# A change to a kernel

A Trainium2 kernel in Tile. Each change is traced through the code before it is run; then its result is given, and at the end why.

## The inputs

From the reference program:

~~~python
D_MODEL = 1024
BATCH = 1
SEQ = 512
DEPTH = 1
D_MIX = D_MODEL
D_CONV = D_MIX // 2
D_ATTN = D_MIX - D_CONV
HEAD_DIM = 64
N_HEADS = D_ATTN // HEAD_DIM
CONV_KERNEL = 31
DILATED_BRANCHES = ((128, 1), (512, 4), (2048, 16))
ROPE_THETA = 10000.0
N_EXPERTS = 32
TOP_K = 4
D_FF = D_MODEL
SWIGLU_LIMIT = 7.0
SWIGLU_ALPHA = 1.702
EXPERT_BLOCK = 128
LN_EPS = 1e-5
DEEPNORM_ALPHA = float((2 * DEPTH) ** 0.25)
DEEPNORM_BETA = float((8 * DEPTH) ** -0.25)
D_IN_PROJ = 2 * D_CONV + 3 * D_ATTN
kernel_name = "hymba_conformer_dilated_moe_deepnorm"
_drawn_inputs = setup_inputs
def setup_inputs(seed: int = 0) -> dict:
    key = jax.random.key(seed)
    ks = jax.random.split(key, 24)
    def nrm(k, shape, scale):
        return jax.random.normal(k, shape, jnp.float32) * scale
    L = DEPTH
    w_in = nrm(ks[2], (L, D_MODEL, D_IN_PROJ), D_MODEL ** -0.5)
    v_scale = jnp.concatenate([jnp.ones((D_IN_PROJ - D_ATTN,), jnp.float32),
                               jnp.full((D_ATTN,), DEEPNORM_BETA, jnp.float32)])
    w_in = w_in * v_scale
    positions = jnp.broadcast_to(jnp.arange(SEQ, dtype=jnp.int32), (BATCH, SEQ))
    return {
        "x": nrm(ks[0], (BATCH, SEQ, D_MODEL), 1.0),
        "positions": positions,
        "w_in": w_in,
        "conv_w": nrm(ks[3], (L, CONV_KERNEL, D_CONV), CONV_KERNEL ** -0.5),
        "conv_b": nrm(ks[4], (L, D_CONV), 0.02),
        "conv_ln_g": 1.0 + nrm(ks[5], (L, D_CONV), 0.02),
        "conv_ln_b": nrm(ks[6], (L, D_CONV), 0.02),
        "conv_pw_w": nrm(ks[7], (L, D_CONV, D_CONV), D_CONV ** -0.5 * DEEPNORM_BETA),
        "conv_pw_b": nrm(ks[8], (L, D_CONV), 0.02),
        "w_out": nrm(ks[9], (L, D_MIX, D_MODEL), D_MIX ** -0.5 * DEEPNORM_BETA),
        "ln1_g": 1.0 + nrm(ks[10], (L, D_MODEL), 0.02),
        "ln1_b": nrm(ks[11], (L, D_MODEL), 0.02),
        "router_w": nrm(ks[12], (L, D_MODEL, N_EXPERTS), D_MODEL ** -0.5),
        "router_b": nrm(ks[13], (L, N_EXPERTS), 0.01),
        "exp_w_gate": nrm(ks[14], (L, N_EXPERTS, D_MODEL, D_FF), D_MODEL ** -0.5),
        "exp_b_gate": nrm(ks[15], (L, N_EXPERTS, D_FF), 0.02),
        "exp_w_up": nrm(ks[16], (L, N_EXPERTS, D_MODEL, D_FF), D_MODEL ** -0.5),
        "exp_b_up": nrm(ks[17], (L, N_EXPERTS, D_FF), 0.02),
        "exp_w_down": nrm(ks[18], (L, N_EXPERTS, D_FF, D_MODEL), D_FF ** -0.5 * DEEPNORM_BETA),
        "exp_b_down": nrm(ks[19], (L, N_EXPERTS, D_MODEL), 0.02),
        "ln2_g": 1.0 + nrm(ks[20], (L, D_MODEL), 0.02),
        "ln2_b": nrm(ks[21], (L, D_MODEL), 0.02),
    }
def setup_inputs(seed=0):
    import zlib
    import numpy as np
    out = dict(_drawn_inputs(seed))
    spreads = {}
    factors = {'conv_b': 6.098,
     'conv_ln_g': 4.778,
     'conv_ln_b': 8.0,
     'conv_pw_b': 4.698,
     'router_b': 2.929,
     'exp_b_gate': 8.0,
     'exp_b_up': 8.0,
     'exp_b_down': 6.497,
     'ln2_g': 2.95,
     'ln2_b': 2.748}
    for name, (base, spread) in spreads.items():
        noise = np.random.default_rng([zlib.crc32(name.encode()), seed]).standard_normal(out[name].shape)
        drawn = base * np.exp(spread * noise) if base else spread * noise
        out[name] = __import__('jax').numpy.asarray(drawn.astype(out[name].dtype))
    for name, factor in factors.items():
        out[name] = (out[name] * factor).astype(out[name].dtype)
    return out
~~~

## The kernel

This version passes the check below. Parts that the changes do not touch are left out, as marked.

~~~python
import math
from contextlib import ExitStack
import concourse.bass as bass
import concourse.tile as tile
from concourse import mybir
from concourse.bass import ds
from concourse._compat import with_exitstack
F32 = mybir.dt.float32
F32R = mybir.dt.float32r
BF = mybir.dt.bfloat16
I32 = mybir.dt.int32
U32 = mybir.dt.uint32
AF = mybir.ActivationFunctionType
OP = mybir.AluOpType
AX = mybir.AxisListType
T, D, H, E, NE, TOPK = 512, 1024, 8, 64, 32, 4
TT, KT = T // 128, D // 128
# ... lines 18 to 23 left out
NBLK = [3] + [4] * 5 + [3] * 7 + [2] * 15 + [1] * 4
TURNS = "32222422422242223331324231433211"
def plan():
    by = {n: [p for p in range(1, NE) if NBLK[p] == n] for n in (4, 3, 2, 1)}
    seq = [0] + [by[int(n)].pop(0) for n in TURNS[1:]]
    rows, n = [], 0
    for p in seq:
        if p == seq[-1]:
            n = -(-n // 4) * 4
        rows.append((p, [((n + b) // 4, (n + b) % 4) for b in range(NBLK[p])]))
        n = max(n + NBLK[p], 4)
    return rows, -(-n // 4)
C_ID, C_MASK, C_INVF, C_SGN, C_TRI, C_IOTA1, C_IOTA32 = 0, 128, 640, 641, 672, 800, 1312
C_QOFF, C_P1, C_EID, C_KEYC, C_KEYR, C_HI, C_CAP, C_HM, CN = 1344, 1345, 1346, 1347, 1348, 1380, 1384, 1416, 1418
def shape_constants():
# ... lines 39 to 57 left out
    c[:, C_CAP:C_CAP + 32] = 32 * np.array(NBLK)
    return c
CTAIL, JORD = 4, (4, 5, 6, 7, 0, 1, 2, 3)
BANKS = (2, 2, 2, 1, 1)
RANK0 = 3.0
LASTC = NE - 4
WARM0, WARM1 = 4, (2, 2, 7)
# ... lines 65 to 72 stand in the diff
            h03=30077.5, h10=-29940.7, h11=-29916.5, h12=-28628.2, h13=29953.8, h20=-30149.1, h21=-29999.6,
            h22=-30000.2, h23=-29732.5, h30=-30005.0, h31=-30148.1, h32=-29918.2, h33=-29997.2, id=-29884.0,
            job00=-29870.9, job01=-29934.3, job10=-30162.9, job11=-30158.7, job20=-28622.0, job21=-28565.6,
            job30=-29989.7, job31=30039.4, ld2=-28535.6, lw00=-28507.2, lw01=30072.0, lw02=30170.5, lw03=30256.5,
            lw10=-28498.7, lw11=-28513.4, lw12=-28452.9, lw13=30139.5, lw20=30234.5, lw30=30160.3, lx0=-30018.4,
            lx1=-29711.4, lx2=-29878.0, lx3=-29754.7, n0=30143.2, n1=30039.4, n2=30145.1, n3=-28663.3,
# ... lines 79 to 93 left out
class Plan:
# ... lines 95 to 103 left out
    def op(self, engs, dur, fn, r=(), w=(), tab=None, after=(), bufs=(), group=None):
        i = len(self.tasks)
        deps, used = set(a for a in after if not isinstance(a, str)), set(bufs)
        late = [a for a in after if isinstance(a, str)]
        for k in list(r) + list(w):
            if isinstance(k, Buf):
                used.add(k)
# ... lines 111 to 115 left out
        for k in r:
            if k not in w:
                self.readers.setdefault(k, []).append(i)
        used = [b for b in used if b.kind is not None]
        for b in used:
            b.users.append(i)
        durs = dur if isinstance(dur, tuple) else (dur,) * len(engs)
        self.tasks.append((engs, durs, fn, deps, late, used, tab, group or self.group))
        return i
    def links(self, named):
        n = len(self.tasks)
        self.preds = [set(t[3]) for t in self.tasks]
        for i, t in enumerate(self.tasks):
            for g in t[4]:
                self.preds[i].update(named[g])
        self.succ = [[] for _ in range(n)]
        for i in range(n):
            for p in self.preds[i]:
                self.succ[p].append(i)
        self.length = [None] * n
        for i in range(n):
            stack = [i]
            while stack:
                j = stack[-1]
                todo = [s for s in self.succ[j] if self.length[s] is None]
                if todo:
                    stack += todo
                else:
                    t = self.tasks[j]
                    self.length[j] = min(t[1]) + (1.0 if "D" in t[0] else 0.2) + max(
                        (self.length[s] for s in self.succ[j]), default=0.0)
                    stack.pop()
    def order(self, lags):
        tasks, n = self.tasks, len(self.tasks)
        rank = [self.length[i] - lags.get(tasks[i][7], 0.0) for i in range(n)]
        free = dict(P=0.0, V=0.0, A=0.0, G=0.0, D=1.7)
        at = {k: {j: 0.0 for j in range(len(v))} for k, v in self.kinds.items()}
        given, held, users, busy = {}, {}, {}, {}
# ... lines 154 to 163 left out
        while early:
            cand, least = [], 1e9
            for i, es in early.items():
                engs, durs, _, _, _, used, tab, _ = tasks[i]
                t0 = 0.0
                for b in used:
                    if b not in held:
                        a = at[b.kind]
                        if b.n != given.get(b.kind, 0) or not a:
                            t0 = None
                            break
                        t0 = max(t0, min(a.values()))
                if t0 is None:
                    continue
                o = None
                for x, e in enumerate(engs):
                    st = max(t0, free[e], es[x])
                    for b in used:
# ... lines 182 to 186 left out
                    if o is None or key < o[0]:
                        o = (key, st, e, st + durs[x])
                cand.append((o[1], i, o[2], o[3]))
# ... lines 190 to 192 left out
            used, tab = tasks[i][5:7]
# ... lines 194 to 196 left out
            free[e], eng[i], end[i] = fin, e, fin + (0.8 if e == "D" else 0.0)
            for b in used:
# ... lines 199 to 209 left out
            out.append((st, end[i], i, e, {b: held[b] for b in used}))
# ... lines 211 to 216 left out
    def run(self, lags):
        for _, _, i, e, places in self.order(lags):
# ... lines 219 to 222 left out
def tile_layer(ctx: ExitStack, tc: tile.TileContext, x, positions, w_in, conv_w, conv_b, conv_ln_g,
# ... lines 224 to 227 left out
    V, S, P, G, SP = nc.vector, nc.scalar, nc.tensor, nc.gpsimd, nc.sync
# ... lines 229 to 232 left out
    px = ctx.enter_context(tc.tile_pool(name="both", bufs=2))
# ... lines 234 to 240 left out
    def piece():
        i = turn.pop(0)
        turn.append(i)
        count[0] += 1
        return ring[i].rearrange("p (k a) f -> p k (a f)", a=2)
    def expert_loads(tag, e):
        def gu_piece(c):
            def f():
                ei = e()
                t = piece().rearrange("p (g k) f -> p g k f", g=2)
                for gu, src in enumerate((exp_w_gate, exp_w_up)):
# ... lines 252 to 265 left out
    def advance(used=1):
        freed[0] += used
        while stream and count[0] - freed[0] < size[0]:
            stream.pop(0)()
    cst = per.tile([128, CN], F32, name="cst")
    acc = per.tile([128, TT, D], F32, name="acc")
    aux = per.tile([128, TT, NE, 5], BF, name="aux")
    aux0 = per.tile([128, TT, 5], BF, name="aux0")
    Gf = per.tile([128, TT, NE], F32, name="Gf")
    identb = per.tile([128, 128], BF, name="identb")
    sel = per.tile([128, 48], F32, name="sel")
    top = per.tile([128, TT, 8], F32, name="top")
    hot4 = per.tile([128, TT, 4, NE], BF, name="hot4")
    tri = per.tile([128, 128], BF, name="tri")
    onesb = per.tile([128, 128], BF, name="onesb")
# ... lines 281 to 286 left out
    perm = per.tile([128, NE], BF, name="perm")
# ... lines 288 to 290 left out
    fp = fr.enter_context(tc.tile_pool(name="front", bufs=1))
    pb = fr.enter_context(tc.tile_pool(name="banks", bufs=1, space=PSUM))
    def tiles(n, name, shape, dt=F32):
# ... lines 294 to 310 left out
    def warm(t, n):
        for _ in range(n):
            P.matmul(t.rearrange("p (a c) -> p a c", a=4), onesb, onesb[:, None, :].to_broadcast([128, 4, 128]), start=True,
                     stop=True)
    class Late:
        def __init__(self, f):
            self.f, self.v = f, None
        def __call__(self):
            if self.v is None:
                self.v = self.f()
            return self.v
    C = [fp.tile([128, T], F32, name=f"c{i}") for i in range(12)]
# ... lines 323 to 325 left out
    at = [sum(BANKS[:i]) for i in range(6)]
    bankk = ("pu", "ps", "pt", "po", "cvb")
    kinds = dict(zip(bankk, (banks[at[i]:at[i + 1]] for i in range(5))))
    kinds.update(
        dg=tiles(3 if max(PTAPS) else 1, "dg", [128, 128]), wh=[px.tile([128, KT, 128], F32R, name="wh") for _ in range(2)],
        wl=[px.tile([128, KT, 128], F32R, name="wl") for _ in range(2)], sg=tiles(2, "sg", [128, T]), psb=C[0:2], kt=C[2:3],
        qr=C[3:5] + [acc[:, 2, 0:T]], gt=[acc[:, 2, T:D], acc[:, 3, T:D]],
        vt=[a.rearrange("p (a t) -> p a t", a=TT) for a in (C[5], C[6], acc[:, 3, 0:T])], s3=C[7:9],
        s2=[a[:, 0:384] for a in C[9:11]], s0=[a[:, 384:T] for a in C[9:11]], s1=[C[11][:, 0:256], C[11][:, 256:T]],
        st=tiles(16, "st", [128, 4]), kz=kzs, lst=tiles(4, "lst", [128, 20]), zn=[Late(lambda i=i: zns()[:, i]) for i in range(2)])
    pl = Plan(kinds, bankk)
    op, buf = pl.op, pl.buf
    def dma(nbytes, dst, src, r=(), w=(), **kw):
        return op("D", max(0.45, nbytes / 359e3), lambda e: SP.dma_start(dst() if callable(dst) else dst, src), r, w, **kw)
# ... lines 340 to 343 left out
    def rk(i, c=None):
        return [("ring", i, j) for j in range(4)] if c is None else [("ring", i, c)]
    def load_win(i, c0, parts):
        for j in range(parts):
            pl.group = f"lw{i}{j}"
            n = 512 // parts
            cs = slice(j * n, (j + 1) * n)
            dma(4096 * n * 128 // 128 * 8 // 8, ring[i][:, :, cs],
                w_in[0, :, c0 + j * n:c0 + (j + 1) * n].rearrange("(k p) f -> p k f", p=128),
                w=rk(i) if parts == 1 else rk(i, j))
# ... lines 354 to 356 left out
    for tt in range(TT):
# ... lines 358 to 361 left out
    cw = buf("sg")
    dma(62000, lambda: cw.t[0:KW], conv_w[0], w=[(cw, 0)], bufs=[cw])
    for i, v in enumerate((conv_b, conv_ln_g, conv_ln_b, conv_pw_b)):
# ... lines 365 to 375 left out
    def x_trans(tt, hf):
# ... lines 377 to 384 left out
        xts.append(op("P", 0.75, f, [("acc", tt), "id"], [b]))
        copy(512, lambda: xh[ix], bv, [b], [("xh", tt, hf)])
        op("V", 0.6, lambda e: V.tensor_tensor(xl[ix], bv(), xh[ix].bitcast(F32), OP.subtract),
           [b, ("xh", tt, hf)], [("xl", tt, hf)])
    for tt in range(TT):
# ... lines 390 to 402 left out
        V.tensor_scalar(kk, kk, MAGIC, None, op0=OP.subtract)
# ... lines 404 to 408 left out
    op("V", 0.6, lambda e: V.scalar_tensor_tensor(cosT, ang, -1.0, ang, op0=OP.mult, op1=OP.max), [], ["ang"])
    op("A", 0.61, lambda e: S.activation(cosT, cosT, AF.Sin, bias=hpi[:, 0:1], scale=-1.0), [], ["ang"], tab="sin")
    op("V", 0.4, lambda e: V.tensor_scalar(sinT, sinT, cst[:, C_SGN:C_SGN + 1], None, op0=OP.mult), ["cst"], ["kk"])
# ... lines 412 to 426 left out
    last_pass, conv_last, RING = [], {}, dict(gt=0, a=1, k=2, q=3, v=0)
    def unit(n, c, pairs=False):
        pl.group = f"u_{n}{c}"
        wh, wl, b = buf("wh"), buf("wl"), buf("pu")
# ... lines 431 to 437 left out
        for n_, o, sr in cuts:
            copy(n_, (lambda o: lambda: o(wh.t))(o), (lambda sr: lambda: sr)(sr), rk(RING[n], c), [wh], after=order_u[0])
            order_u[0] = [len(pl.tasks) - 1]
            op("VG", (0.07 + n_ / 960, 0.15 + n_ / 475), (lambda o, sr: lambda e: (V if e == "V" else G).tensor_tensor(
                o(wl.t), sr, o(wh.t).bitcast(F32), OP.subtract))(o, sr), rk(RING[n], c) + [wh], [wl])
        cuts = 2 if c == 0 and n in ("gt", "a") else 1
        for h in range(cuts):
            ts, tts = slice(h * T // cuts, (h + 1) * T // cuts), range(h * TT // cuts, (h + 1) * TT // cuts)
            for pas, (w, xx, nm) in enumerate(((wh, xh, "xh"), (wl, xh, "xh"), (wh, xl, "xl"))):
# ... lines 447 to 451 left out
                last_pass.append(order_u[1][0])
        pl.group = f"r_{n}{c}"
        return b
    def conv(c):
# ... lines 456 to 484 left out
                op("V", 0.663, (lambda j: lambda e: V.scalar_tensor_tensor(
                    b.t, u[:, c, j:j + T], cT[:, c, j:j + 1], b.t, op0=OP.mult, op1=OP.add))(j), [("u", c), "cT"], [b])
        cvs.append(op("V", 0.6, lambda e: V.tensor_tensor(cv[:, c], cv[:, c], b.t, OP.add), [b], [k]))
    def glu(c):
        g, sg = unit("gt", c), buf("sg")
        op("A", 0.48, lambda e: S.activation(sg.t, g.t, AF.Tanh, scale=0.5), [g], [sg], tab="exp")
        a = unit("a", c)
        op("V", 0.6, lambda e: V.scalar_tensor_tensor(u[:, c, PADW:PADW + T], sg.t, 1.0, a.t, op0=OP.add, op1=OP.mult),
           [sg, a], [("u", c)])
# ... lines 494 to 505 left out
    def again(name, shape=(128, T), dt=F32R):
        return Late(lambda: fp.tile(list(shape), dt, name=name))
    uh = again("u", (128, 4, PADW + T))
    ah = {k: (lambda k=k: uh()[:, k, 0:T]) for k in range(4)}
    clp = [Late(lambda: px.tile([128, 2, T], F32R, name="wh")) for _ in range(2)]
# ... lines 511 to 514 left out
    wl2 = [Late(lambda i=i: wpool.tile([128, KT, 512], F32R, name=f"wt{i}")) for i in range(2)]
# ... lines 516 to 518 left out
    def pair(c):
        kb, ksw, t1, kz = unit("k", c, True), buf("sg"), buf("kt"), buf("kz")
        rope(kb, ksw)
        op("V", 0.6, lambda e: V.tensor_tensor(t1.t, kb.t, cosT, OP.mult), ["ang", kb], [t1])
# ... lines 523 to 525 left out
                V.tensor_scalar(kz.t[:, h], t1.t, cst[:, C_HM + h:C_HM + h + 1], None, op0=OP.mult) if e == "V" else
                S.activation(kz.t[:, h], t1.t, AF.Copy, scale=cst[:, C_HM + h:C_HM + h + 1])))(h), [t1, "cst"], [(kz, h)],
               bufs=[kz], after=xts)
        qb, qsw, qr = unit("q", c, True), buf("sg"), buf("qr")
        rope(qb, qsw)
        op("V", 0.6, lambda e: V.tensor_tensor(qr.t, qb.t, cosT, OP.mult), ["ang", qb], [qr], after=xts)
        sbuf_tt(lambda: qr.t, lambda: qr.t, lambda: qsw.t, OP.add, [(qsw, 4)], [qr], bufs=[qsw])
        vb, vT, vt, vp = unit("v", c), buf("sg"), buf("vt"), buf("pt")
# ... lines 534 to 540 left out
        def head(tt, h):
# ... lines 542 to 544 left out
            b, s, st, pt, pp = buf("ps"), buf(f"s{tt}"), buf("st"), buf("pt"), buf("psb")
            scores.append(op("P", max(n / 600, 0.32), lambda e: P.matmul(b.t[:, 0:n], qr.t[:, tt * 128:n], kz.t[:, h, 0:n], start=True,
                                                              stop=True), [qr, (kz, h)], [b], bufs=[kz]))
            op("V", 0.07 + n / 960, lambda e: V.tensor_tensor_reduce(
                out=s.t, in0=b.t[:, 0:n], in1=mask, scale=-0.125, scalar=3e38, op0=OP.add, op1=OP.min,
                accum_out=st.t[:, 0:1]), [b, "cst"], [s, st])
# ... lines 551 to 565 left out
            pvs.append(op("P", (0.05 if h else 0.22) * (tt + 1), pv, [pp, vt], [(po, h, tt)], bufs=[po]))
        for tt in range(TT):
# ... lines 568 to 573 left out
                op("V", 0.2, (lambda ts: lambda e: V.tensor_tensor(al[7]()[:, ts], po.t[:, ts], ah[7]()[:, ts].bitcast(F32),
                                                                   OP.subtract))(ts), r + [("ah", 7, tt)], [("al", 7, tt)],
                   bufs=[po])
# ... lines 577 to 580 left out
    def conv_tail():
# ... lines 582 to 592 left out
            op("V", 0.6, (lambda c: lambda e: V.tensor_tensor(cv[:, c], cv[:, c], pm.t, OP.subtract))(c), [pm], [("cv", c)])
# ... lines 594 to 603 left out
        for o in range(4):
# ... lines 605 to 608 left out
            pws.append(op("P", 3.41, f, rk(1) + [("u", c) for c in range(4)], [b]))
# ... lines 610 to 617 left out
    lastpv = pvs[-1]
    pl.group = "ld2"
    for tt in range(TT):
        dma(524288, acc[:, tt], x[0, tt * 128:(tt + 1) * 128, :], w=[("acc", tt)], after=pvs + cvs)
    for hf, i in ((0, 2), (1, 3)):
        dma(2097152, ring[i], w_out[0, :, hf * 512:(hf + 1) * 512].rearrange("(k p) f -> p k f", p=128), w=rk(i))
# ... lines 624 to 631 stand in the diff
        if k < 7:
            src = cv[:, k] if k < 4 else attT[:, k - 4]
            ix = copy(512, (lambda k: lambda: ah[k]())(k), (lambda src: lambda: src)(src),
                      [("cv", k) if k < 4 else ("att", k - 4)], [("ah", k)], after=pws if k < 4 else pvs), op(
                "VG", (0.6, 1.25), (lambda k, src: lambda e: (V if e == "V" else G).tensor_tensor(
                    al[k](), src, ah[k]().bitcast(F32), OP.subtract))(k, src),
                [("ah", k), ("cv", k) if k < 4 else ("att", k - 4)], [("al", k)], after=last_pass if k < 4 else pvs)
            (csp if k < 4 else asp).extend(ix)
        for hf in range(2):
            pl.group = f"w{k}{hf}"
            w = ring[2 + hf][:, k]
            copy(512, (lambda k, hf: lambda: wh2[k, hf]())(k, hf), (lambda w: lambda: w)(w), rk(2 + hf),
                 [("wh", k, hf)], after=pvs if k > 5 and hf else last_pass)
            op("VG", (0.6, 1.25), (lambda k, hf, w: lambda e: (V if e == "V" else G).tensor_tensor(
                wl2[hf]()[:, k], w, wh2[k, hf]().bitcast(F32), OP.subtract))(k, hf, w), rk(2 + hf) + [("wh", k, hf)],
               [("wl", k, hf)], after=last_pass if hf == 0 else pws)
# ... lines 648 to 650 left out
    ndone = dict(after=last_pass)
    kinds["zt"] = [again(f"c{8 + i}", (128, 4, 128), F32) for i in range(4)]
    for i, v in enumerate((ln1_g, ln1_b)):
        dma(524288, lnps[i], bc(v, D), w=[("ln", i)], after=pvs)
# ... lines 655 to 658 left out
    for gu, src in enumerate((exp_b_gate, exp_b_up)):
# ... lines 660 to 662 left out
    gwb, pgt = buf("sg"), buf("pt")
    gw = lambda: gwb.t.rearrange("p (k a e) -> p k a e", k=KT, a=2)
    op("P", 0.05, lambda e: P.transpose(pgt.t[:, 0:16], gb.t[0:16, 0:128], ident[0:16, 0:16]), [gb, "id"], [(pgt, 0)],
       bufs=[pgt], after=[lastpv])
    op("A", 0.07, lambda e: S.activation(gbT.t[:, 0:16], pgt.t[:, 0:16], AF.Copy), [(pgt, 0)], [gbT], bufs=[pgt])
    for a in range(2):
        op("V", 0.34, (lambda a: lambda e: V.tensor_tensor(
            gw()[:, :, a], rwn, gbT.t[:, a * 8:a * 8 + 8][:, :, None].to_broadcast([128, KT, NE]), OP.mult))(a), ["ang", gbT], [(gwb, a)],
           bufs=[gwb], after=[lastpv])
    gsb = buf("sg")
# ... lines 673 to 678 left out
       bufs=[pgt])
# ... lines 680 to 689 left out
    mg = lambda: bfs_()[:, 0].rearrange("p (t a e) -> p t a e", t=TT, a=4)
    def bias_parts(gu):
# ... lines 692 to 694 left out
        op("A", 0.95, lambda e: S.activation(bT_()[:, gu], t0(), AF.Copy), r, w)
        op("VG", (1.14, 2.3), lambda e: (V if e == "V" else G).tensor_tensor(t0(), t0(), bT_()[:, gu], OP.subtract), w, r)
        for j in (1, 2):
            rr = slice(j * 32, (j + 1) * 32)
            op("A", 0.95, (lambda rr: lambda e: S.activation(bT_()[rr, gu], t0()[rr], AF.Copy))(rr), r, w)
        op("VG", (1.14, 2.3), lambda e: (V if e == "V" else G).tensor_tensor(
            t0()[64:96], t0()[64:96], bT_()[64:96, gu], OP.subtract), w, r)
        op("A", 0.95, lambda e: S.activation(bT_()[64:96, gu], t0()[64:96], AF.Copy), r, w)
    for gu in range(2):
        bias_parts(gu)
    def job(tt, hf, lst):
# ... lines 706 to 708 left out
        order = JORD
        for i, k in enumerate(order):
# ... lines 711 to 714 left out
            op("P", 0.645, f, [("wl", k, hf), ("wh", k, hf)] + ([("ah", 7, tt), ("al", 7, tt)] if k == 7 else
                                                             [("ah", k), ("al", k)]), [b])
        c = slice(hf * 512, (hf + 1) * 512)
        op("V", 0.6, lambda e: V.scalar_tensor_tensor(acc[:, tt, c], acc[:, tt, c], ALPHA, b.t, op0=OP.mult, op1=OP.add),
           [b, ("acc", tt)], [("z", tt, hf)])
# ... lines 720 to 736 left out
    lgb, lsts = buf("ps"), [buf("lst") for _ in range(TT)]
    for hf in range(2):
        for tt in range(TT):
            job(tt, hf, lsts[tt])
    for tt in range(TT):
# ... lines 742 to 751 left out
        def choose(e, lst=lst, lg=lg, tt=tt):
# ... lines 753 to 760 left out
            V.tensor_tensor(hot4[:, tt], cst[:, None, C_IOTA32:C_IOTA32 + NE].to_broadcast([128, 4, NE]),
                            f4[:, :, None].to_broadcast([128, 4, NE]), OP.is_equal)
# ... lines 763 to 780 left out
        stores.append(("x1d", tt))
# ... lines 782 to 785 left out
        for tt in range(TT):
# ... lines 787 to 790 left out
    op("V", 0.1, lambda e: V.scalar_tensor_tensor(rk0, pr0.t[:, 0:TT], 1.0, mg()[:, :, 0, 0], op0=OP.add, op1=OP.mult),
       [pr0], ["rk0"])
# ... lines 793 to 795 left out
    held = {0: [("wl", k, 0) for k in range(8)], 1: [("wl", k, 1) for k in range(8)], 4: [("wh", k, 0) for k in range(8)],
            5: [("wh", k, 1) for k in range(6)] + [(a, 7, t) for a in ("ah", "al") for t in range(TT)]}
    for n, i in enumerate(turn[0:6]):
# ... lines 799 to 802 left out
        op("D", 5.85, load, [], rk(i) + ["turn"] + held.get(i, []))
# ... lines 804 to 813 left out
    bT, bfs = bT_(), bfs_()
    MG, mrep = (bfs[:, i].rearrange("p (t a e) -> p t a e", t=TT, a=4) for i in range(2))
    MGT = bfs[:, 2].rearrange("p (t c) -> p t c", t=TT)
# ... lines 817 to 821 left out
    mw = mo.enter_context(tc.tile_pool(name="mw", bufs=2, reuse_waits="tile"))
    gd = mo.enter_context(tc.tile_pool(name="gd", bufs=4, space=PSUM, reuse_waits="tile"))
    cb = mo.enter_context(tc.tile_pool(name="cb", bufs=3, space=PSUM, reuse_waits="tile"))
    sl = mo.enter_context(tc.tile_pool(name="sl", bufs=1, space=PSUM, reuse_waits="tile"))
    iota1 = cst[:, C_IOTA1:C_IOTA1 + T]
    rows32 = mw.tile([128, 4, 128], BF, name="rows32", bufs=1)
    def hot(members, rank):
        oh = mw.tile([128, TT, 128], BF, name="oh")
        used = sum(m[2] for m in members)
        if used < 4:
            V.memset(oh[:, :, used * 32:128], 0.0)
        for p, r0, nr, b0 in members:
            for tt in range(TT):
                V.tensor_scalar(oh[:, tt, r0 * 32:(r0 + nr) * 32], iota1[:, b0 * 32:(b0 + nr) * 32], rank(p, tt), None,
                                op0=OP.is_equal)
        return oh
    def by_slot(members, oh, auxp, ps, cols):
        for p, r0, nr, b0 in members:
            for tt in range(TT):
                for r in range(r0, r0 + nr):
                    P.matmul(ps[r * 32:(r + 1) * 32, cols], oh[:, tt, r * 32:(r + 1) * 32], auxp(p, tt)[:, cols],
                             start=(tt == 0), stop=(tt == TT - 1))
    def by_row(used, ss, ps, cols):
        for r in range(used):
            P.matmul(ps[:, 8 + 5 * r + cols.start:8 + 5 * r + cols.stop], rows32[:, r], ss[:, cols], start=True, stop=True)
        return ps[:, 8:28].rearrange("p (r j) -> p r j", j=5)[:, 0:used, cols]
    def gather(st, sv):
        used, tk = st["used"], st["tk"]
        V.tensor_reduce(tk[:, 4:4 + used], sv, axis=AX.X, op=OP.add)
        V.tensor_scalar(tk[:, 4:4 + used], tk[:, 4:4 + used], 4.0, cst[:, C_QOFF:C_QOFF + 1], op0=OP.mult, op1=OP.add)
        idx = mw.tile([128, 4], I32, name="idx", bufs=3)
        V.tensor_scalar(idx[:, 0:used], tk[:, 4:4 + used], 0.0, None, op0=OP.max)
        xg = mw.tile([128, 4, 256], F32, name="xg")
        for r in range(used):
            G.indirect_dma_start(out=xg[:, r], out_offset=None, in_=x1d[:, :],
                                 in_offset=bass.IndirectOffsetOnAxis(ap=idx[:, r:r + 1], axis=0))
# ... lines 858 to 864 stand in the diff
        return ss, tk
    TOK, GATE, ALL = slice(0, 2), slice(2, 5), slice(0, 5)
    def slots(members, rank, auxp, pool=(sl, "sl")):
        oh = hot(members, rank)
        yield None
        used = sum(m[2] for m in members)
        n = used * 32
        ps = pool[0].tile([128, 512], F32, name=pool[1])
        by_slot(members, oh, auxp, ps, ALL)
        ss, tk = slot_tiles(used)
        V.tensor_copy(ss[0:n, 0:5], ps[0:n, 0:5])
        V.tensor_reduce(tk[0:n, 0:1], ps[0:n, TOK], axis=AX.X, op=OP.add)
        yield None
        st = dict(tk=tk, used=used)
        sv = by_row(used, ss, ps, ALL)
        gather(st, sv[:, :, TOK])
        V.tensor_reduce(tk[:, 8:8 + used], sv[:, :, GATE], axis=AX.X, op=OP.add)
        yield st
    def xpose(st, rows=None):
        if "xT" not in st:
            st["xT"] = mw.tile([128, 4, 8, 32], F32, name="xTg")
        n = rows or slice(0, st["used"])
        V.transpose(st["xT"][:, n].rearrange("p r b t -> p (r b t)"),
                    st["xg"][:, n].rearrange("p r (b c k) -> p (r b) k c", b=4, k=2))
# ... lines 889 to 895 stand in the diff
        V.tensor_scalar(um.rearrange("p (h k c) -> p h k c", h=2, k=4), up, LIMIT, -LIMIT, op0=OP.min, op1=OP.max)
        V.scalar_tensor_tensor(um, um, 1.0, gm, op0=OP.add, op1=OP.mult)
        V.scalar_tensor_tensor(um, um, st["tk"][:, 8 + r:9 + r], sg, op0=OP.mult, op1=OP.mult)
        V.transpose(st["hT"][:, r].rearrange("p b t -> p (b t)"), um)
    def expert(tag, rows, sel, tick, pool=(gd, "gd"), small=lambda: None, keep=False):
        ps = [pool[0].tile([128, 2, 256], F32, name=pool[1]) for _ in rows]
        bv = bT.rearrange("p g (h q j) -> p g h q j", h=2, q=4)
        for c in range(4):
            w = got[tag, "gu", c].rearrange("p g k (h q j) -> p k g h q j", h=2, q=4)
            for i, (st, r) in enumerate(rows):
                if c == 0:
                    for q in range(4):
                        P.matmul(ps[i][q * 32:(q + 1) * 32], sel[0:96], bv[:, :, :, q], start=True, stop=False)
                for k in range(2):
                    for q in range(4):
                        P.matmul(ps[i][q * 32:(q + 1) * 32], st["xT"][:, r, c * 2 + k], w[:, k, :, :, q], start=False,
# ... lines 912 to 914 left out
                if c == 3:
                    swiglu(st, r, ps[i])
# ... lines 917 to 919 left out
        while i < len(rows):
            st, r = rows[i]
            if r % 2 == 0 and i + 1 < len(rows) and rows[i + 1] [0] is st:
                units.append((st, r, 2))
                i += 2
            else:
                units.append((st, r, 1))
                i += 1
        ds_ = [pool[0].tile([128, 512], F32, name=pool[1]) for _ in units]
        for c in range(2):
            w = got[tag, "dn", c].rearrange("p k (b q c) -> p k q b c", b=4, q=4)
            for u_, (st, r, n) in enumerate(units):
                d = ds_[u_]
                for k in range(4):
                    kw = dict(start=(c == 0 and k == 0), stop=(c == 1 and k == 3))
                    for j in range(4):
                        if n == 2:
                            P.matmul(d[j * 32:(j + 1) * 32], st["hT"][:, r + j % 2, c * 4 + k],
                                     w[:, k, 2 * (j // 2):2 * (j // 2) + 2], **kw)
                        else:
                            P.matmul(d[j * 32:(j + 1) * 32, 0:256], st["hT"][:, r, c * 4 + k], w[:, k, j], **kw)
            advance()
            tick(4 + c)
        if keep:
# ... lines 944 to 951 stand in the diff
                  for j in range(1024 // w)]
            for o, a in oa:
# ... lines 954 to 972 stand in the diff
        for b, (g, r) in enumerate(rows):
            if members[g] and members[g][-1][0] == p:
                q_, r0, nr, b0 = members[g][-1]
                members[g][-1] = (p, r0, nr + 1, b0)
            else:
                members[g].append((p, r, 1, b))
    def place_expert(p):
        reg = []
        def f():
            if not reg:
                reg.append(SP.value_load(eidi[0:1, p:p + 1], min_val=0, max_val=NE - 1) if p else 0)
            return ds(reg[0], 1)
        return f
    places = {p: place_expert(p) for p, rows in order[1:]}
    for p, rows in order[1:]:
        stream += expert_loads(p, places[p])
    first_place = places[order[1][0]]
    def last_load():
# ... lines 991 to 993 left out
        for i, a in enumerate((ln2_g, ln2_b)):
            SP.dma_start(t[0:1, 2 + i], bass.AP(tensor=a.tensor, offset=a.offset, ap=[[0, 1], [1, D]]))
    stream.insert(len(stream) - 6 * (NE - 1 - LASTC) - 6, last_load)
    GS, combs = {}, []
    def begin(i):
        return [(g, s_) for g in range(len(GS), last_group(i) + 1)
                for s_ in [slots(members[g], lambda p, tt: rk1[:, tt, p:p + 1], lambda p, tt: aux[:, tt, p])]
                if next(s_, 0) is None]
    def middle(new):
        for g, s_ in new:
# ... lines 1004 to 1017 stand in the diff
        return order[min(i, NE - 1)][1][-1][0]
    assert members[0] == [(0, 0, NBLK[0], 0)]
    n0 = NBLK[0] * 32
    oh0 = hot(members[0], lambda p, tt: rk0[:, tt:tt + 1])
    ps0 = gd.tile([128, 512], F32, name="gd")
    by_slot(members[0], oh0, lambda p, tt: aux0[:, tt], ps0, TOK)
    for r in range(4):
        V.tensor_copy(rows32[:, r].rearrange("p (q t) -> p q t", q=4),
                      identb[:, None, r * 32:(r + 1) * 32].to_broadcast([128, 4, 32]))
# ... lines 1027 to 1033 stand in the diff
    selr = mw.tile([128, NE, 32], BF, name="selr", bufs=1)
    key = mw.tile([128, 3 * NE], F32, name="key", bufs=1)
    rank = mw.tile([128, 2], F32, name="rank", bufs=1)
    eidb = mw.tile([128, 1], BF, name="eidb", bufs=1)
    bd = bfs[:, 3, 0:128].rearrange("p (a e) -> p a e", a=4)
    mp = bfs[:, 3, 128:256].rearrange("p (t e) -> p t e", t=TT)
    for tt in range(TT):
# ... lines 1041 to 1043 left out
    for tt in range(TT):
        P.matmul(pc[:, 0:NE], onesb, MG[:, tt, 0], start=(tt == 0), stop=(tt == TT - 1))
    warm(wm, WARM1[0])
    for tt in range(TT):
# ... lines 1048 to 1054 left out
    V.tensor_scalar(perm, cst[:, C_IOTA32:C_IOTA32 + NE], rank[:, 1:2], None, op0=OP.is_equal)
# ... lines 1056 to 1063 left out
    g4 = mw.tile([128, D], F32, name="hT")[:, 0:T].rearrange("p (t k e) -> p t k e", t=TT, k=4)
# ... lines 1065 to 1067 left out
    V.tensor_reduce(sm, ex, axis=AX.X, op=OP.add)
# ... lines 1069 to 1074 left out
    xpose(GS[0], slice(0, 1))
    V.tensor_tensor(g4[:, :, 0], Gf, MG[:, :, 1], OP.subtract)
    V.tensor_copy(MG[:, :, 2], g4[:, :, 0])
    xpose(GS[0], slice(1, 2))
    V.tensor_tensor(MG[:, :, 3], g4[:, :, 0], MG[:, :, 2], OP.subtract)
    xpose(GS[0], slice(2, 3))
# ... lines 1081 to 1084 left out
    def setup():
        ptb = cb.tile([128, TT, 128], BF, name="cb")
        for tt in range(TT):
# ... lines 1088 to 1091 left out
        yield
        pp = cb.tile([128, TT, 4, NE], F32, name="cb")
        for tt in range(TT):
# ... lines 1095 to 1098 left out
        V.tensor_reduce(tk0[:, 8:8 + NBLK[0]], by_row(NBLK[0], ss0, ps0, GATE), axis=AX.X, op=OP.add)
        yield
        pr = cb.tile([128, TT, NE], F32, name="cb")
        for tt in range(TT):
# ... lines 1103 to 1105 left out
        V.scalar_tensor_tensor(rk1, pr, 1.0, mp, op0=OP.add, op1=OP.mult)
        b = begin(LOOK)
        yield
        middle(b)
        yield
        finish(b)
        V.tensor_copy(selr, perm[:, :, None].to_broadcast([128, NE, 32]))
        for tt in range(TT):
            S.activation(acc[:, tt], acc[:, tt], AF.Copy, scale=ALPHA)
        yield
    def add_bias():
        t = got["last"]
        GT = mw.tile([128, T], F32, name="cg")
        ps = cb.tile([128, 512], F32, name="cb")
        for tt in range(TT):
            P.transpose(ps[0:NE, tt * 128:(tt + 1) * 128], Gf[:, tt], ident)
        V.tensor_copy(GT[0:NE], ps[0:NE])
        bdp = t[0:NE, 0].rearrange("p (b q c) -> p q b c", b=4, q=4)
        yield
        for tt in range(TT):
            for hf in range(2):
                ps = cb.tile([128, 512], F32, name="cb")
                P.matmul(ps, GT[0:NE, tt * 128:(tt + 1) * 128], bdp[:, 2 * hf:2 * hf + 2], start=True, stop=True)
                c = slice(hf * 512, (hf + 1) * 512)
                V.tensor_tensor(acc[:, tt, c], acc[:, tt, c], ps, OP.add)
            yield
        for i in range(4):
            c = slice(i % 2 * 512, (i % 2 + 1) * 512)
            ps = cb.tile([128, 512], F32, name="cb")
            P.matmul(ps, one1, t[0:1, 2 + i // 2, c], start=True, stop=True)
            S.activation(t[:, i // 2, c], ps, AF.Copy)
            if i % 2:
                yield
    eps2 = mw.tile([128, 1], F32, name="eps2", bufs=1)
    V.memset(eps2, EPS)
    one1 = mw.tile([1, 128], F32, name="one1", bufs=1)
    V.memset(one1, 1.0)
    cap = cst[:, C_CAP:C_CAP + NE]
    ov = mw.tile([128, 4, NE], F32, name="ov", bufs=1)
    nit = mw.tile([1, 1], I32, name="nit", bufs=1)
    def overflow():
        pcs = cb.tile([128, 512], F32, name="cb")
        for tt in range(TT):
            P.matmul(pcs[:, 0:NE], onesb, mp[:, tt], start=(tt == 0), stop=(tt == TT - 1))
        V.tensor_tensor(ov[:, 0], pcs[:, 0:NE], cap, OP.subtract)
        V.tensor_scalar(ov[:, 1], ov[:, 0], 0.0, None, op0=OP.is_gt)
        for r in range(1, 4):
            V.scalar_tensor_tensor(ov[:, 1], ov[:, 0], 128.0 * r, ov[:, 1], op0=OP.is_gt, op1=OP.add)
        V.tensor_copy(ov[:, 2], ov[:, 1])
        for sft in (1, 2, 4, 8, 16):
            V.tensor_copy(ov[:, 3], ov[:, 2])
            V.tensor_tensor(ov[:, 2, sft:NE], ov[:, 3, sft:NE], ov[:, 3, 0:NE - sft], OP.add)
        V.tensor_tensor(ov[:, 1], ov[:, 2], ov[:, 1], OP.subtract)
        V.tensor_copy(nit, ov[0:1, 2, NE - 1:NE])
        yield
    def rounds():
        n_it = nc.values_load(nit[0:1, 0:1], min_val=0, max_val=64)
        ctr = mw.tile([128, 1], F32, name="ctr", bufs=1)
        V.memset(ctr, 0.0)
        with tc.For_i(0, n_it, 1):
            se = mw.tile([128, 4, NE], F32, name="se", bufs=1)
# ... lines 1167 to 1171 left out
            lr = mw.tile([128, 16], F32, name="lr", bufs=1)
            V.tensor_reduce(lr[:, 0:1], se[:, 1], axis=AX.X, op=OP.add)
            t3 = mw.tile([128, 5, NE], F32, name="t3", bufs=1)
            ax = mw.tile([128, TT, 5], BF, name="ax", bufs=1)
            axf = mw.tile([128, TT, 5], F32, name="axf", bufs=1)
# ... lines 1177 to 1186 left out
            sel = mw.tile([128, 32], BF, name="sel", bufs=1)
            V.tensor_copy(sel, lr[:, 1:2].to_broadcast([128, 32]))
            V.tensor_tensor(se[0:1, 3], eidf, se[0:1, 0], OP.mult)
            V.tensor_reduce(lr[0:1, 2:3], se[0:1, 3], axis=AX.X, op=OP.add)
            ei = mw.tile([1, 1], I32, name="ei", bufs=1)
            V.tensor_copy(ei, lr[0:1, 2:3])
# ... lines 1193 to 1203 stand in the diff
            last_rows()
    def stats(z):
        st = mw.tile([128, 16], F32, name="lst", bufs=4)
        for hf in range(2):
            V.bn_stats(st[:, hf * 6:hf * 6 + 6], z[:, hf * 512:(hf + 1) * 512])
        V.bn_aggr(st[:, 12:14], st[:, 0:12])
        S.activation(st[:, 14:15], st[:, 13:14], AF.Sqrt, bias=eps2)
        return st
    def outputs():
# ... lines 1213 to 1215 left out
        zn = [None] * TT
        for tt in range(TT + 1):
            if tt < TT:
                st = stats(acc[:, tt])
                V.reciprocal(st[:, 14:15], st[:, 14:15])
                V.tensor_scalar(st[:, 15:16], st[:, 12:13], st[:, 14:15], -1.0, op0=OP.mult, op1=OP.mult)
# ... lines 1222 to 1228 stand in the diff
                SP.dma_start(out[0, (tt - 1) * 128:tt * 128, :], o)
            yield
        ps = cb.tile([128, 512], F32, name="cb")
        for q in range(4):
            for tt in range(TT):
                P.matmul(ps[q * 32:(q + 1) * 32, 0:256], ohl[:, tt], acc[:, tt, q * 256:(q + 1) * 256], start=(tt == 0),
                         stop=(tt == TT - 1))
        S.activation(zl, ps[:, 0:256], AF.Copy)
# ... lines 1237 to 1239 left out
        yield
    def quarter(t, q):
        return t[q * 32:(q + 1) * 32].rearrange("p (b q c) -> p q b c", b=4, q=4)[:, q]
    def last_rows():
        V.tensor_tensor(zl, zl, dl[:, 0:256], OP.add)
        st = mw.tile([128, 16], F32, name="lst", bufs=4)
        V.bn_stats(st[:, 0:6], zl)
        ps = cb.tile([128, 512], F32, name="cb")
        for r in range(4):
            P.matmul(ps[:, r * 6:r * 6 + 6], quarters[:, r], st[:, 0:6], start=True, stop=True)
        V.bn_aggr(st[:, 12:14], ps[:, 0:24])
# ... lines 1251 to 1258 left out
    done = 0
    first = setup()
    new = []
    for i, (p, rows) in enumerate(order):
        def tick(c):
# ... lines 1264 to 1270 stand in the diff
            if c == 4:
# ... lines 1272 to 1288 stand in the diff
    ohl = mw.tile([128, TT, 32], F32, name="ohl", bufs=1)
    for tt in range(TT):
        V.tensor_scalar(ohl[:, tt], iota1[:, 0:32], rk1[:, tt, pl_:pl_ + 1], None, op0=OP.is_equal)
    tf = mw.tile([128, 2], F32, name="tf", bufs=1)
    ti = mw.tile([128, 1], I32, name="ti", bufs=1)
    V.tensor_scalar(tf[0:32, 0:1], gl["tk"][0:32, 0:1], 0.0, 2.0 * T, op0=OP.is_equal, op1=OP.mult)
    V.scalar_tensor_tensor(ti[0:32], gl["tk"][0:32, 0:1], -1.0, tf[0:32, 0:1], op0=OP.add, op1=OP.add)
# ... lines 1296 to 1298 left out
    def tick(c):
        if c == 4:
            ready_x(ngrp - 1)
        for _ in range(ENDC[c]):
            fill()
        for _ in range(ENDO[c]):
            next(outs, 0)
# ... lines 1306 to 1318 left out
def kernel(**inputs):
# ... lines 1320 to 1324 left out
    def give(name, a):
        arrays[f"in_{name}_dram"] = a
        args.append(nc.dram_tensor(f"in_{name}_dram", a.shape, mybir.dt.from_np(a.dtype), kind="ExternalInput").ap())
# ... lines 1328 to 1330 left out
    args.append(nc.dram_tensor("out_0_dram", (1, T, D), F32, kind="ExternalOutput").ap())
# ... lines 1332 to 1335 left out
~~~

## The check

Each version is built for the chip and then run in the instruction-level simulator with its race detector on. The run must end, and the outputs must be finite and agree with the reference within bounds. A version can fail by a data race, a semaphore race, a deadlock, NaN or inf, wrong values, a read of memory that it has not written, or a refusal by the build. The simulator fills memory that was never written with NaN and refuses most reads of bytes that still belong to an earlier tile. Tile gives a tile its slot at its first write; tiles of one tag take their slots in the order in which the code first writes them, while other ready work may be reordered; a deadlock over slots is found when the kernel is built.

## Change 1, to the kernel above

~~~diff
--- before.py
+++ after.py
@@ -65,8 +65,8 @@
 WARM2 = (0, 0, 0, 14, 0, 0)
 XBANKS = ("pu", "pu", "ps", "ps", "pt", "pt", "pu", "pu")
 LOOK = 2
-FILLS = (1, 1, 1, 1, 1, 1)
-ENDC, ENDO = (20, 20, 20, 20, 0, 0), (0, 3, 2, 6, 0, 0)
+FILLS = {False: (1, 1, 0, 3, 0, 1), True: (2, 2, 0, 1, 0, 1)}
+ENDC, ENDO = (99, 99, 99, 99, 0, 0), (0, 3, 2, 6, 0, 0)
 PTAPS, GTAPS = (0,) * 4, (8,) * 4
 LAGS = dict(V=1.0, bias=-28556.5, c0=30039.3, c1=30045.5, c2=-28570.8, c3=-29890.6, conv0=-29716.5, conv1=30103.6,
             conv2=-29862.2, conv3=30102.0, e0=30070.0, gw=-29862.0, h00=30081.6, h01=-29841.7, h02=-29913.8,
@@ -624,8 +624,8 @@
     lnps = [Late(lambda i=i: fp.tile([128, D], F32, name=f"kz{i}")) for i in range(2)]
     lnbs = Late(lambda: fp.tile([128, 2, D], F32, name="attT"))
     zns = Late(lambda: fp.tile([128, 2, D], F32, name="cv"))
-    bT_ = Late(lambda: px.tile([96, 2, D], BF, name="wl"))
     bfs_ = Late(lambda: px.tile([128, 4, TT * 4 * NE], BF, name="wl"))
+    bT_ = Late(lambda: (bfs_(), px.tile([96, 2, D], BF, name="wl"))[1])
     asp, csp = [], []
     for k in (4, 5, 6, 0, 1, 2, 3, 7):
         pl.group = f"w{k}"
@@ -858,7 +858,7 @@
         st["xg"] = xg
     def slot_tiles(used):
         ss = mw.tile([128, 8], BF, name="ss")
-        tk = mw.tile([128, 16], F32, name="tk", bufs=4)
+        tk = mw.tile([128, 16], F32, name="tk", bufs=8)
         if used < 4:
             V.memset(ss, 0.0)
             V.memset(tk, 0.0)
@@ -889,7 +889,7 @@
     def swiglu(st, r, ps):
         if "hT" not in st:
             st["hT"] = mw.tile([128, 4, 8, 32], F32, name="hT")
-        gm, um, sg = (mw.tile([128, 256], F32, name=n) for n in ("gm", "um", "sg"))
+        gm, um, sg = (mw.tile([128, 256], F32, name=n, bufs=b) for n, b in (("gm", 1), ("um", 2), ("sg", 1)))
         gate, up = (ps[:, i].rearrange("p (h c k) -> p h k c", h=2, k=4) for i in range(2))
         V.tensor_scalar(gm.rearrange("p (h k c) -> p h k c", h=2, k=4), gate, LIMIT, None, op0=OP.min)
         S.activation(sg, gm, AF.Sigmoid, scale=SALPHA)
@@ -944,8 +944,7 @@
             return ds_
         for u_, (st, r, n) in enumerate(units):
             if "yh" not in st:
-                st["yh"] = px.tile([128, D], F32R, name="wh")
-                st["yl"] = mw.tile([128, D], F32R, name="yl")
+                place_y(st)
             d = ds_[u_]
             w = 1024 // (2 if n == 2 else 4)
             oa = [((slice(r * 32, r * 32 + 32 * n), slice(j * w, (j + 1) * w)), d[j * 32 * n:(j + 1) * 32 * n, 0:w])
@@ -954,19 +953,29 @@
                 S.activation(st["yh"][o], a, AF.Copy)
             for o, a in oa:
                 V.tensor_tensor(st["yl"][o], a, st["yh"][o].bitcast(F32), OP.subtract)
-    def combine(st):
-        n = st["used"] * 32
-        cg = mw.tile([128, T], F32R, name="cg")
-        V.tensor_scalar(cg, iota1, st["tk"][:, 0:1], None, op0=OP.is_equal)
+    ys = {}
+    def place_y(st):
+        g = st["g"]
+        while any(g - 3 in c[1] for c in combs):
+            fill()
+        if g % 3 not in ys:
+            ys[g % 3] = px.tile([128, D], F32R, name="wh" if g % 3 < 2 else "wl")
+        st["yh"], st["yl"] = ys[g % 3], mw.tile([128, D], F32R, name="yl", bufs=3)
+    def combine(sts):
+        parts = []
+        for st in sts:
+            cg = mw.tile([128, T], F32R, name="cg")
+            V.tensor_scalar(cg, iota1, st["tk"][:, 0:1], None, op0=OP.is_equal)
+            parts += [(cg, st[y], st["used"] * 32) for y in ("yh", "yl")]
         yield
         for tt in range(TT):
             for hf in range(2):
                 c = slice(hf * 512, (hf + 1) * 512)
                 ps = cb.tile([128, 512], F32, name="cb")
-                P.matmul(ps, cg[0:n, tt * 128:(tt + 1) * 128], st["yh"][0:n, c], start=True, stop=False)
-                P.matmul(ps, cg[0:n, tt * 128:(tt + 1) * 128], st["yl"][0:n, c], start=False, stop=True)
+                for j, (cg, y, n) in enumerate(parts):
+                    P.matmul(ps, cg[0:n, tt * 128:(tt + 1) * 128], y[0:n, c], start=(j == 0), stop=(j == len(parts) - 1))
                 V.tensor_tensor(acc[:, tt, c], acc[:, tt, c], ps, OP.add)
-            yield
+                yield
     order, ngrp = plan()
     members = [[] for _ in range(ngrp)]
     for p, rows in order:
@@ -1004,14 +1013,14 @@
             next(s_)
     def finish(new):
         for g, s_ in new:
-            GS[g] = next(s_)
+            GS[g] = dict(next(s_), g=g)
     def ready_x(n):
         for g in range(n + 1):
             if "xT" not in GS[g]:
                 xpose(GS[g])
     def fill():
         while combs:
-            if next(combs[0], 0) is None:
+            if next(combs[0][0], 0) is None:
                 return
             combs.pop(0)
     def last_group(i):
@@ -1027,7 +1036,7 @@
     ss0, tk0 = slot_tiles(NBLK[0])
     V.tensor_copy(ss0[0:n0, TOK], ps0[0:n0, TOK])
     V.tensor_reduce(tk0[0:n0, 0:1], ps0[0:n0, TOK], axis=AX.X, op=OP.add)
-    GS[0] = dict(tk=tk0, used=NBLK[0])
+    GS[0] = dict(tk=tk0, used=NBLK[0], g=0)
     gather(GS[0], by_row(NBLK[0], ss0, ps0, TOK))
     sel0 = mw.tile([128, 32], BF, name="sel0", bufs=1)
     V.tensor_scalar(sel0, cst[:, C_EID:C_EID + 1].to_broadcast([128, 32]), 0.0, None, op0=OP.is_equal)
@@ -1193,11 +1202,12 @@
             V.tensor_scalar(ctr, ctr, 1.0, None, op0=OP.add)
             reg = SP.value_load(ei[0:1, 0:1], min_val=0, max_val=NE - 1)
             st = list(slots([(0, 0, 4, 0)], lambda p, tt: lr[:, 4 + tt:5 + tt], lambda p, tt: ax[:, tt], (cb, "cb")))[2]
+            st["g"] = 0
             xpose(st)
             stream[:] = expert_loads("loop", lambda: ds(reg, 1))
             advance(0)
             expert("loop", [(st, r) for r in range(4)], sel, lambda c: None)
-            for _ in combine(st):
+            for _ in combine([st]):
                 pass
             for _ in outputs():
                 pass
@@ -1222,7 +1232,7 @@
                 zn[tt] = mw.tile([128, D], F32, name="xg")
                 S.activation(zn[tt], acc[:, tt], AF.Identity, bias=st[:, 15:16], scale=st[:, 14:15])
             if tt:
-                o = mw.tile([128, D], F32, name=("yl", "yl", "xTg", "hT")[tt - 1])
+                o = mw.tile([128, D], F32, name=("yl", "yl", "xTg", "hT")[tt - 1], bufs=3 if tt < 3 else 2)
                 V.tensor_tensor(o.rearrange("p (b q c) -> p q b c", b=4, q=4),
                                 zn[tt - 1].rearrange("p (q b c) -> p q b c", q=4, b=4), gv, OP.mult)
                 G.tensor_tensor(o, o, b2, OP.add)
@@ -1264,7 +1274,7 @@
             if c == 0:
                 middle(new)
             if c == 0 and i == 1:
-                combs.append(overflow())
+                combs.append([overflow(), (), False])
             if c == 1:
                 finish(new)
                 new.clear()
@@ -1272,17 +1282,24 @@
                 ready_x(last_group(i + 1))
             if c == 5:
                 new.extend(begin(i + 1 + LOOK))
-            for _ in range(FILLS[c]):
+            if c == 0 and combs and combs[0][2]:
+                combs[0][2] = False
+                fill()
+            for _ in range(FILLS[len(rows) > 2][c]):
                 fill()
         if i + 1 < NE:
             expert(p, [(GS[g], r) for g, r in rows], selr[:, p] if p else sel0, tick, small=lambda: next(first, 0))
         else:
             break
         if i == LASTC:
-            combs.append(add_bias())
-        while done < ngrp - 1 and order[i + 1][1][0][0] > done:
-            combs.append(combine(GS[done]))
-            done += 1
+            combs.append([add_bias(), (), False])
+        ready = order[i + 1][1][0][0] if i + 1 < NE - 1 else ngrp - 1
+        while done < ready:
+            n = 2 if done < ngrp - 3 else 1
+            if done + n > ready:
+                break
+            combs.append([combine([GS[g] for g in range(done, done + n)]), range(done, done + n), True])
+            done += n
     gl = GS[ngrp - 1]
     pl_, rl = order[-1]
     assert rl == [(ngrp - 1, 0)] and members[-1] == [(pl_, 0, 1, 0)]
~~~

### Trace

1. Hunks in order.
- FILLS becomes a dict keyed by a bool, and ENDC becomes 99s.
- `bT_` now calls `bfs_()` first (px tag "wl", 2 slots).
- tk goes from 4 to 8 slots.
- gm and sg go to 1 slot; um is stated as 2.
- `place_y` replaces the per-group yh tile with three kept tiles `ys` (two "wh", one "wl"); yl goes to 3 slots.
- `combine` takes a list of groups, makes one cg per group, and yields after each half.
- `finish`, `GS[0]` and the loop's `st` gain "g".
- `combs` entries become `[generator, groups, flag]`, and `fill` reads `combs[0][0]`.
- The outputs' "yl" tiles state bufs=3.
- Groups are queued in pairs.

2. Names and shapes. The three places that append to `combs` (overflow, add_bias, combine) all append three-element lists. `c[1]` is `()` or a range, so `g - 3 in c[1]` is legal. `FILLS[len(rows) > 2][c]` has six entries for c 0..5. `st["g"]` exists for group 0 (`g=0`), for later groups (`dict(next(s_), g=g)`) and for the loop (`st["g"] = 0`). The copied dict is the only one kept after `finish`. The last expert's group `gl` is read with "tk", which the copy carries.

3. Group counts. NBLK sums to 3+20+21+30+4 = 78. Expert 0 takes 3 blocks and n becomes 4. The other experts except the last add 74, giving n = 78. The last is rounded to 80 and sits at (20,0), so ngrp = 21. Pairs are taken while `done < 18`: (0,1) to (16,17), then 18 and 19 singly. For i=30, `ready` is 20, so both singles are queued. Group 20 goes through the keep path. No group is skipped or combined twice.

4. Can `place_y(g)` overwrite `ys[g % 3]` while g-3 has not even been queued? The while loop sees only queued groups. When expert i first touches g, the earlier queueing used `ready = order[i][1][0][0]`. An expert has at most 4 blocks and so spans at most two groups; ready is g or g-1. Take g-1. If g-3 is even, its pair is (g-3, g-2), and done+2 = g-1 <= ready, so it is queued. If g-3 is odd, its pair (g-4, g-3) was queued earlier. In the tail, g=19: 16 belongs to (16,17), and ready is at least 18. g=18: 15 belongs to (14,15). So g-3 is queued or already popped, and the loop drains it.

5. Does the while loop end? `fill` returns after one step or pops an exhausted generator. Each call consumes a step, so the entry holding g-3 leaves `combs`. All its matmul reads of `ys[g % 3]` are then written before the new `S.activation(st["yh"][o], ...)`. It is the same tile, so the write-after-read dependency is tracked by Tile across TensorE and ScalarE.

6. First trips. Group 0 finishes at i=0; ready is 1 and 0+2 > 1, so nothing is queued. At i=1, c==0, overflow is appended to an empty list, its flag is False, and FILLS gives 1 fill. Overflow emits everything before its only yield. Experts 1 and 2 fill group 1, so at the end of i=2 ready is 2 and (0,1) is queued with its flag True. At i=3, c==0 the flagged fill makes both cg tiles; more fills follow. Group 2 is placed at the end of i=3; -1 is in no entry.

7. The "wl" tag is the suspicious place: `ys[2]` is a third tile beside bfs and bT in two slots. bT is read by every expert at `bv[:, :, :, q]`, so its slot cannot be given. bfs holds MG, mrep, MGT, bd and mp. Are any read after group 2 is placed? mg feeds rk0 in the front part; MG feeds the counts and `g4`; mp feeds rk1 in `setup` and the sums in `overflow`. Setup runs under expert 0's calls to `next(first, 0)`; overflow runs at i=1. Both precede i=3. Later printed users (`ohl`, `begin`, `add_bias`) read rk1, aux and Gf. The first lines of the round loop are left out and cannot be checked.

8. Which slot does `ys[2]` obtain? bfs is called first now, though bT may be written first, since `bias_parts` needs less than the choices. The allocation is described as taking from a free pool; then the slot freed by bfs serves, whatever the order, and bT keeps its own. If slots went round by call order, bfs is also the older. Only a rotation by first write would ask for bT's slot and lock up, and nothing printed shows that. Sizes agree: bfs 4×512×2 = 4096 bytes, bT 2×1024×2 = 4096, y 1024×4 = 4096, the earlier weights 8×128×4 = 4096.

9. "wh": ys[0] and ys[1] follow the two clp tiles, which belong to the front part, and are then never replaced. No later "wh" tile is made in the printed lines, the loop included, because `ys[0]` is reused there.

10. yl with 3 slots. At `place_y(g)` the live ones are g-1 and g-2, and g-3 was emitted in full. The outputs make two yl tiles after every combine has been written: at the last expert c==0 runs 99 fills, while the backlog is add_bias plus at most a few combines of 9 steps each. The outputs' bufs values, 3 for "yl" and 2 for "xTg" and "hT", agree with the other uses.

11. tk with 8 slots. A new tk at expert i's `middle` reaches last_group(i+2). With blocks such as 4, 3, 3 starting at block 3 of group r, this is at most r+3, and the slot belonged to r-5. The previous expert placed r-1 at least, so r-4 and older are popped. The read `st["tk"][:, 0:1]` of r-5 is already emitted. No cycle here. With the old 4 slots the longer wait for pairs would have been short.

12. cg has the pool's 2 slots. One combine holds at most two, and entries of `combs` run one after another, so the next pair and add_bias's GT come after all reads of the previous pair. In the PSUM group, `start=(j == 0)` and `stop` at the last of 4 (or 2) matmuls; each half has its own cb tile of 512 fp32, one bank, as the Trainium skill's PSUM page requires. Both halves of the sum add into acc once.

13. Rows read: `y[0:n]` with n = used*32. Group 0 has 96, group 19 has 64; these are the rows that the experts write. Lanes are F32R on both operands. No unwritten row is reached.

14. gm and sg with 1 slot: the next gm write waits for `um` and `sg` readers of the row before, all emitted earlier. It serialises without a cycle. Space: yl +4096, tk +256, gm and sg -1024 each, net +2304 bytes per partition; the total cannot be formed from the printed lines.

15. add_bias reads `got["last"]` at its first step, which cannot precede the end of i=28. `last_load` sits before the last 24 pieces, ahead of expert 28's loads, so the name is set. In the round loop, `place_y` has g=0, and -3 is in no range.

16. Weighing. No fault is established. The riskiest new access is `ys[2]` in the bfs slot; it is closed by overflow being emitted in one step at i=1, before the first group 2 write at i=3. What remains is slot policy for "wl" (a build deadlock) and space. The forecast is that the version will pass.

Verdict before the run: it passes the check (chance of passing: 77 in 100).

### Result

The version passed the check.

## Why change 1 passed

A near version deadlocked:

~~~text
DeadlockException: Deadlock detected!
Tile tk_5923 (needed by I-5925, InstTensorReduce from kernel.py::876) is waiting for a slot of tag 'tk' (without tag= or offset=, a tile's tag is its name) of pool 'mw' (bufs=4); all of that tag's slots are held by tk_4597, tk_4995, tk_5484, tk_5704.
If the tiles on a line above must be live at the same time, raise bufs= for their tag or give some of them another tag.
  line 1347, in kernel: with tile.TileContext(nc) as tc:
~~~

From that version to this one:

~~~diff
--- before.py
+++ after.py
@@ -625,6 +625,6 @@
     lnbs = Late(lambda: fp.tile([128, 2, D], F32, name="attT"))
     zns = Late(lambda: fp.tile([128, 2, D], F32, name="cv"))
-    bT_ = Late(lambda: px.tile([96, 2, D], BF, name="wl"))
     bfs_ = Late(lambda: px.tile([128, 4, TT * 4 * NE], BF, name="wl"))
+    bT_ = Late(lambda: (bfs_(), px.tile([96, 2, D], BF, name="wl"))[1])
     asp, csp = [], []
     for k in (4, 5, 6, 0, 1, 2, 3, 7):
@@ -859,5 +859,5 @@
     def slot_tiles(used):
         ss = mw.tile([128, 8], BF, name="ss")
-        tk = mw.tile([128, 16], F32, name="tk", bufs=4)
+        tk = mw.tile([128, 16], F32, name="tk", bufs=8)
         if used < 4:
             V.memset(ss, 0.0)
@@ -960,6 +960,5 @@
             fill()
         if g % 3 not in ys:
-            ys[g % 3] = (px.tile([128, D], F32R, name="wh") if g % 3 < 2 else
-                         bfs.rearrange("p a b -> p (a b)").bitcast(F32R))
+            ys[g % 3] = px.tile([128, D], F32R, name="wh" if g % 3 < 2 else "wl")
         st["yh"], st["yl"] = ys[g % 3], mw.tile([128, D], F32R, name="yl", bufs=3)
     def combine(sts):
@@ -1276,5 +1275,5 @@
                 middle(new)
             if c == 0 and i == 1:
-                combs.append((overflow(), ()))
+                combs.append([overflow(), (), False])
             if c == 1:
                 finish(new)
@@ -1284,4 +1283,7 @@
             if c == 5:
                 new.extend(begin(i + 1 + LOOK))
+            if c == 0 and combs and combs[0][2]:
+                combs[0][2] = False
+                fill()
             for _ in range(FILLS[len(rows) > 2][c]):
                 fill()
@@ -1291,5 +1293,5 @@
             break
         if i == LASTC:
-            combs.append((add_bias(), ()))
+            combs.append([add_bias(), (), False])
         ready = order[i + 1][1][0][0] if i + 1 < NE - 1 else ngrp - 1
         while done < ready:
@@ -1297,5 +1299,5 @@
             if done + n > ready:
                 break
-            combs.append((combine([GS[g] for g in range(done, done + n)]), range(done, done + n)))
+            combs.append([combine([GS[g] for g in range(done, done + n)]), range(done, done + n), True])
             done += n
     gl = GS[ngrp - 1]
~~~

The place most likely to break is the lifetime of `tk`. Its last read is `V.tensor_scalar(cg, iota1, st["tk"][:, 0:1], ...)` in `combine`. Pairing groups, and waiting in `combs`, moves that read later in the code. Meanwhile `middle(new)` writes tiles for groups up to `last_group(i+2)`.

If expert i starts in group r, that reaches at most r+3. That is a bound: with the printed `TURNS` it reaches r+2, which with four slots needs the tile of r-2. The combine of r-2 is queued by then, but its first step can still come after `middle(new)`, as at expert 16, where group 12 needs the slot of group 8. With `bufs=8` even r+3 needs only r-5. The previous expert placed r-1 or later, so `place_y` has drained r-4 and every older entry.

The near version kept `bufs=4`. Its message shows four `tk` tiles held and tk_5923 unable to get a slot for its `InstTensorReduce`; likely that is `V.tensor_reduce(tk[0:n, 0:1], ...)`. The message does not print which instructions hold the four; the deferred `cg` reads are the likely ones.

The added flagged `fill()` runs at `c == 0` after `middle(new)`, where `FILLS` already gave one or two steps, so at that expert it moves no `cg` read ahead of the new tiles; it is not run with four slots. Nor is `bufs=8` without it. The deciding rule, a slot is not reissued until its tile's accessors are done, is how Tile releases tiles, and it locks up where the engine issues in the order written, with that last read behind the waiting write; the message itself says only that four tiles hold all the slots.

On a chip. No chip run of this version is shown, and a pass in the simulator leaves that open.

The trace in hindsight. The forecast was right. Step 11 decided it: r+3 against r-5, and it noted that four slots "would have been short", which the near version's message bears out. Recounted: 78 blocks, 21 groups, pairs to (16,17), 9 yields per combine, 4096+256-2048 = 2304 bytes. Step 16 ranked `ys[2]` above `tk` as the riskiest access; the near run broke at `tk`. Step 8 rested on a guess about the slot policy for "wl"; the pass settles only that the build found slots there. Steps 7 and 9 leave unseen lines open.

To carry over. When a change delays or batches the last reader of a tile, count how many newer tiles of its tag the code writes before that read is emitted, including look-ahead, and compare the count with `bufs`.
